# A change to a kernel

A Trainium2 kernel in raw Bass. Each change is traced through the code before it is run; then its result is given, and at the end why.

## The inputs

From the reference program:

~~~python
D_MODEL = 1024
BATCH = 1
SEQ = 512
DEPTH = 2
DEC_BATCH = 1
DEC_SEQ = 64
PAST_LEN = 1024
CHUNK = 64
N_PREV_CHUNKS = 8
N_BAND = N_PREV_CHUNKS + 1
BAND_ROWS = N_PREV_CHUNKS * CHUNK
D_MIX = D_MODEL
HEADS_A = 8
HEAD_DIM_A = 64
WIDTH_A = HEADS_A * HEAD_DIM_A
HEADS_R = 4
HEAD_DIM_R = 128
WIDTH_R = HEADS_R * HEAD_DIM_R
N_PROJ = 3 * WIDTH_A + 4 * WIDTH_R
REL_CLIP = 2 * CHUNK
D_FF = -(-8 * D_MODEL // (3 * 256)) * 256
ROPE_BASE = 10000.0
RMS_EPS = 1e-6
GN_EPS = 1e-5
NEG_INF = -1e30
kernel_name = "hybrid_band_attn_retention_stream_step"
_drawn_inputs = setup_inputs
def setup_inputs(seed: int = 0) -> dict:
    key = jax.random.key(seed)
    ks = jax.random.split(key, 16)
    a_rows = min(BAND_ROWS, PAST_LEN)
    nrm = lambda k, shape, s: jax.random.normal(k, shape, jnp.float32) * s
    return {
        "x_prompt": nrm(ks[0], (BATCH, SEQ, D_MODEL), 1.0),
        "x_sample": nrm(ks[1], (DEC_BATCH, DEC_SEQ, D_MODEL), 1.0),
        "cache_a_k": nrm(ks[2], (DEPTH, DEC_BATCH, a_rows, HEADS_A, HEAD_DIM_A), 1.0),
        "cache_a_v": nrm(ks[3], (DEPTH, DEC_BATCH, a_rows, HEADS_A, HEAD_DIM_A), 1.0),
        "state_ret": nrm(ks[4], (DEPTH, DEC_BATCH, HEADS_R, HEAD_DIM_R, HEAD_DIM_R), 0.5),
        "norm_mix": 1.0 + nrm(ks[5], (DEPTH, D_MODEL), 0.02),
        "w_in": nrm(ks[6], (DEPTH, D_MODEL, N_PROJ), D_MODEL ** -0.5),
        "q_norm": 1.0 + nrm(ks[7], (DEPTH, HEAD_DIM_A), 0.02),
        "k_norm": 1.0 + nrm(ks[8], (DEPTH, HEAD_DIM_A), 0.02),
        "rel_table": nrm(ks[9], (DEPTH, HEADS_A, 2 * REL_CLIP + 1), 0.1),
        "ret_norm": 1.0 + nrm(ks[10], (DEPTH, WIDTH_R), 0.02),
        "w_out": nrm(ks[11], (DEPTH, D_MIX, D_MODEL), D_MIX ** -0.5),
        "norm_ffn": 1.0 + nrm(ks[12], (DEPTH, D_MODEL), 0.02),
        "w_gate": nrm(ks[13], (DEPTH, D_MODEL, D_FF), D_MODEL ** -0.5),
        "w_up": nrm(ks[14], (DEPTH, D_MODEL, D_FF), D_MODEL ** -0.5),
        "w_down": nrm(ks[15], (DEPTH, D_FF, D_MODEL), D_FF ** -0.5),
    }
def setup_inputs(seed=0):
    import zlib
    import numpy as np
    out = dict(_drawn_inputs(seed))
    spreads = {}
    factors = {'q_norm': 8.0,
     'k_norm': 2.693,
     'rel_table': 4.834,
     'ret_norm': 4.476,
     'norm_ffn': 2.759,
     'cache_a_k': 8.0,
     'cache_a_v': 8.0}
    for name, (base, spread) in spreads.items():
        noise = np.random.default_rng([zlib.crc32(name.encode()), seed]).standard_normal(out[name].shape)
        drawn = base * np.exp(spread * noise) if base else spread * noise
        out[name] = __import__('jax').numpy.asarray(drawn.astype(out[name].dtype))
    for name, factor in factors.items():
        out[name] = (out[name] * factor).astype(out[name].dtype)
    return out
~~~

## The kernel

This version passes the check below. Parts that the changes do not touch are left out, as marked.

~~~python
import concourse.bass as bass
from concourse import mybir
from contextlib import ExitStack
F32 = mybir.dt.float32
F32R = mybir.dt.float32r
ALU = mybir.AluOpType
ACT = mybir.ActivationFunctionType
P = 128
DEPTH = 2
D = 1024
KD = D // P
SEQ, DEC = 512, 64
TOK = SEQ + DEC
HALF = TOK // 2
QT = SEQ // P
TT = QT + 1
HA, DA = 8, 64
HR, DR = 4, 128
WA, WR = HA * DA, HR * DR
CHUNK = 64
REL = 128
DFF = 2816
GROUPS = 2
FT = DFF // P // GROUPS
U_IN = (3 * WA + 4 * WR) // P
U_OUT = D // P
U_LAYER = U_IN + U_OUT + GROUPS * U_OUT
# ... lines 28 to 30 left out
RING = 2
STRIP = 5 * P
LINE = STRIP + P - 1
GAINS = 2 * KD + 2 + WR // P
EV = RING + KD
# ... lines 36 to 47 left out
C_EPS = C_ONE + 1
C_ALL = C_EPS + 2
def gamma(h):
    return 1.0 - 2.0 ** (-5.0 - h)
def tok(t):
    return slice(t * P, t * P + rows(t))
def rows(t):
    return P if t < QT else DEC
# ... lines 56 to 60 left out
    return bass.AP(tensor=ap.tensor, offset=ap.offset + step * (n - 1), ap=dims)
def build(nc, x_prompt, x_sample, cache_k, cache_v, state_in, norm_mix, w_in, q_norm, k_norm, rel_table,
# ... lines 63 to 65 left out
    with ctx:
        ROW = TOK * 4
        base = (nc.sbuf_base + 31) // 32 * 32
        A_X = base
        A_MIX = A_X + KD * ROW
        A_SH = A_MIX + 2 * KD * ROW
        A_W = A_SH + 2 * KD * ROW + 2 * FT * ROW
# ... lines 73 to 77 left out
        def place(name, shape, dt, at):
            return nc.alloc_sbuf_tensor_at(name, shape, dt, offset=at)
        nc.alloc_sbuf_tensor("arena", [P, (A_MISC - base) // 4], F32)
        x = place("x", [P, KD, TOK], F32, A_X)
        mix = place("mix", [P, KD, 2, TOK], F32R, A_MIX)
# ... lines 83 to 107 left out
        st_out = place("st_out", [P, RING, 2, DR], F32, A_SH + 7168)
        stage = place("stage", [P, TT, D], F32, A_SH)
        HROW = HALF * 4
        sums_a = place("sums_a", [P, 4, KH, 2, HALF], F32R, A_SH)
        sums_b = place("sums_b", [P, 3, KH, 2, HALF], F32R, A_MIX)
        A_ACT = A_SH + 2 * KD * ROW
        act = place("act", [P, FT, 2, TOK], F32R, A_ACT)
        ffn_sq = place("ffn_sq", [P, 3, TOK], F32, A_ACT)
        h_f = place("h_f", [P, KH + 2, TOK], F32, A_ACT + 3 * ROW)
        t_f = place("t_f", [P, 4, KH, HALF], F32, A_ACT + (5 + KH) * ROW)
# ... lines 118 to 123 stand in the diff
        A_RAW2 = A_MIX + 2 * KD * ROW - 4 * SLOT
        assert A_LO + 6 * SLOT <= A_ATT and 3 * KH * 2 * HROW <= 2 * KD * ROW - 4 * SLOT
        raw_of = [place(f"raw_of{i}", [P, KD, P], F32, A_W + 2 * SLOT * i) for i in range(RING)]
        hi_of = [place(f"hi_of{i}", [P, KD, P], F32R, A_HI + 4 * SLOT * i) for i in range(RING)]
        lo_of = [place(f"lo_of{i}", [P, KD, P], F32R, A_LO + 4 * SLOT * i) for i in range(RING)]
        DOWN_AT = 6 * SLOT - UNIT
        raw_down = [place(f"raw_down{i}", [P, FT, P], F32, at) for i, at in enumerate((A_RAW2, A_W))]
        hi_down = [place(f"hi_down{i}", [P, FT, P], F32R, A_HI + DOWN_AT * i) for i in range(RING)]
        lo_down = [place(f"lo_down{i}", [P, FT, P], F32R, A_LO + DOWN_AT * i) for i in range(RING)]
# ... lines 133 to 145 left out
        def sb(name, shape, dt=F32):
            return ctx.enter_context(nc.sbuf_tensor(name, shape, dt))
        cst = sb("cst", [P, C_ALL])
        row_f = sb("row_f", [P, TOK])
# ... lines 150 to 154 left out
        o_tok = place("o_tok", [P, RING, TT, P], F32, A_ATT + RING * 2 * SEQ * 4)
        sc_dec = sc.rearrange("p r a b -> p r (a b)")
        strip_odd = place("strip_odd", [P, 2, STRIP], F32, A_STRIP)
        strips = (strip_even, strip_odd)
# ... lines 159 to 165 stand in the diff
        least = sb("least", [P, RING, 2])
        sums = sb("sums", [P, RING, 2])
        rsum = sb("rsum", [P, RING, 2])
        bn = sb("bn", [P, TT, 6])
        mv = sb("mv", [P, TT, 2])
        gnr = sb("gnr", [P, TT])
        gni = sb("gni", [P, TT])
        ps = ctx.enter_context(nc.psum_tensor("ps", [P, 8, 512], F32))
        def sem(name):
            return ctx.enter_context(nc.semaphore(name))
        raw_loaded = [sem(f"raw_loaded{s}") for s in range(RING)]
        hi_done, lo_done, w_used, evacuated = sem("hi_done"), sem("lo_done"), sem("w_used"), sem("evacuated")
        ident_in, const_in, gains_in, gains_ps, gains_set, gain_cur = (sem(n) for n in (
# ... lines 179 to 185 stand in the diff
            "rms_stat", "rms_root", "rms_inv", "rms_bcast", "rms_row"))
        rope_rows = sem("rope_rows")
        qk_masked = sem("qk_masked")
        qk_stat, qk_root, qk_inv, qk_hi, qk_lo, qk_bcast, qk_normed = (sem(n) for n in (
            "qk_stat", "qk_root", "qk_inv", "qk_hi", "qk_lo", "qk_bcast", "qk_normed"))
        ret_ready, tok_ps, tok_evac, g_silu = (sem(n) for n in ("ret_ready", "tok_ps", "tok_evac", "g_silu"))
        ka_out, va_out = sem("ka_out"), sem("va_out")
        strip_loaded = [sem(f"strip_loaded{s}") for s in range(RING)]
        strip_masked = sem("strip_masked")
        kc_loaded = sem("kc_loaded")
        vc_loaded = [sem(f"vc_loaded{s}") for s in range(RING)]
        kct_ps, kct_evac = sem("kct_ps"), sem("kct_evac")
        s_ps, biased, exped, sums_inv, p_scaled, pt_ps, pt_out, pv_done = (sem(n) for n in (
            "s_ps", "biased", "exped", "sums_inv", "p_scaled", "pt_ps", "pt_out", "pv_done"))
        qbd_zero, qbd_ready, spread_in_sb, spread_set = sem("qbd_zero"), sem("qbd_ready"), sem("spread_in_sb"), sem("spread_set")
        ot_out, ot_hi, ot_lo = sem("ot_out"), sem("ot_hi"), sem("ot_lo")
        dmask_loaded = [sem(f"dmask_loaded{s}") for s in range(RING)]
        state_loaded = sem("state_loaded")
        kd_ps, kd_evac, r_ps, decayed, sv_done, qd_ready = (sem(n) for n in (
            "kd_ps", "kd_evac", "r_ps", "decayed", "sv_done", "qd_ready"))
        bn_parts, bn_done, gn_root, gn_inv, gn_normed, or_ps, or_done, or_hi, or_lo = (sem(n) for n in (
            "bn_parts", "bn_done", "gn_root", "gn_inv", "gn_normed", "or_ps", "or_done", "or_hi", "or_lo"))
        st_ps, st_sum, st_swapped, st_done = (sem(n) for n in ("st_ps", "st_sum", "st_swapped", "st_done"))
        st_stored = [sem(f"st_stored{s}") for s in range(RING)]
        gate_silu, act_f, act_hi, act_lo = (sem(n) for n in ("gate_silu", "act_f", "act_hi", "act_lo"))
        h_scaled, h_set, t_set, b_hi, b_lo = (sem(n) for n in ("h_scaled", "h_set", "t_set", "b_hi", "b_lo"))
        pair_loaded = [sem(f"pair_loaded{s}") for s in range(RING)]
        w_summed, f_hi_done, f_lo_done, products = (sem(n) for n in ("w_summed", "f_hi_done", "f_lo_done", "products"))
        p1_out, p15_made, p16_made, c11_out, c12_made, c21_made, c22_made, gate_scaled, down_scaled = (sem(n) for n in (
            "p1_out", "p15_made", "p16_made", "c11_out", "c12_made", "c21_made", "c22_made", "gate_scaled", "down_scaled"))
        passed = {e.engine: sem(f"passed_{i}") for i, e in enumerate((nc.gpsimd, nc.scalar, nc.vector, nc.tensor, nc.sync))}
        y_ps, y_out = sem("y_ps"), sem("y_out")
        y_copied = [sem(f"y_copied{i}") for i in range(2)]
        block = ctx.enter_context(nc.Block())
        ident = cst[:, C_ID:C_ID + P]
        cos, sin = cst[:, C_COS:C_COS + SEQ], cst[:, C_SIN:C_SIN + SEQ]
        def dense(s):
            return ps[:, 2 * s:2 * s + 2, 0:HALF]
        def halves(ap):
            return ap.rearrange("p (a b) -> p a b", a=2)
        def head_rows(h):
            return slice(DA * (h % 2), DA * (h % 2) + DA)
        def x_count(l, which):
            return U_LAYER * l + (RING if which == 0 else U_IN + EV)
# ... lines 230 to 234 left out
        FIRST_DOWN = U_IN + U_OUT
        BANK_1, BANK_5, BANK_6 = 4, 5, (3, 0)
        OPERAND = {name: (sums_a, i) for i, name in enumerate(("B11", "B21", "B22", "T1"))}
# ... lines 238 to 240 left out
        FACTOR_OF = {"A11": "B11", "A12": "B21", "A22": "T4", "S1": "T1", "S2": "T2", "S3": "T3", "S4": "B22"}
        class Pair:
# ... lines 243 to 253 left out
            def at(self, name):
# ... lines 255 to 279 left out
            return 4 + t % (4 if group < 2 else 3)
        def half_bank(i):
            return i % 2 if i < FIRST_R else 6 + i % 2
# ... lines 283 to 306 stand in the diff
                for s in range(2):
                    load_out(0, s)
                sp.wait_ge(tok_evac, 3 * TT * l + TT)
                sp.dma_start(nv_prompt[l, 0].rearrange("(t p) h d -> p t (h d)", p=P), va[:, 0:QT, :]).then_inc(va_out, 16)
                sp.dma_start(nv_sample[l, 0].rearrange("p h d -> p (h d)"), va[0:DEC, QT, :]).then_inc(va_out, 16)
                for s in range(2):
                    load_out(2, s)
                wait_apart(sp, (evacuated, U_LAYER * l + U_IN + EV + 1))
# ... lines 315 to 321 left out
                for g in range(GROUPS):
# ... lines 323 to 325 left out
                    before = U_LAYER * l + (FIRST_DOWN + U_OUT * (g - 1) + RING)
# ... lines 327 to 330 left out
                    def load_next(n):
                        old = n.prev().prev()
                        wait_apart(sp, (f_lo_done, made + n.prev().at("A22") + 1))
                        wait_apart(sp, (w_summed, summed + old.count(4, 4)))
                        for i, w in enumerate((w_gate, w_up)):
                            load_pair(n, i, w)
                    if g:
                        wait_apart(sp, (lo_done, before + U_OUT))
                        for i, w in enumerate((w_gate, w_up)):
                            load_pair(Pair(0, 0, g), i, w)
                    if g == 0:
                        wait_apart(sp, (w_used, before + U_OUT))
                    else:
                        wait_apart(sp, (lo_done, before + U_OUT - 1))
# ... lines 345 to 356 left out
                    def load_down(c, s):
                        load(s, U_LAYER * l + c + (FIRST_DOWN + U_OUT * g + s),
                             w_down[l].rearrange("(g k p) n -> g p k n", g=GROUPS, p=P)[g, :, :, bass.ds((c + s) * P, P)], raw_down)
                    for s in range(2):
                        wait_apart(sp, (f_lo_done, made + (LAST.at("A22") if s == 0 else G_PROD - 1) + 1))
                        wait_apart(sp, (w_summed, summed + 4 * (FT - 1 + s)))
                        load_down(0, s)
# ... lines 364 to 375 stand in the diff
                sp.wait_ge(st_stored[s], 2 * 16 * HR // RING * DEPTH)
# ... lines 377 to 386 stand in the diff
                    if p >= RING:
                        wait_apart(pool, (biased, NA * l + TT * (p - RING + 1)))
                    for hh in range(2):
                        window = lines[bass.ds(l * HA + 2 * p + hh, 1), 0:STRIP]
                        src = bass.AP(tensor=window.tensor, offset=window.offset, ap=[[1, P], [1, STRIP]])
# ... lines 392 to 409 left out
                wait_apart(pool, (w_used, U_LAYER * l + RING + 1))
# ... lines 411 to 423 left out
                nc.gpsimd.memset(qbd[DA:P, :, 0:DA], 0.0).then_inc(qbd_zero, 1)
# ... lines 425 to 440 left out
        def _(eng):
            def hi(slot, count, n, dst, src):
                eng.wait_ge(raw_loaded[slot], count)
                eng.wait_ge(w_used, n + 1)
                nc.scalar.activation(dst[slot][:], src[slot][:], ACT.Copy).then_inc(hi_done, 1)
            def norm_in(l, which, dst, k):
                eng.wait_ge(evacuated, x_count(l, which) + k + 1)
                nc.scalar.activation(dst[:, k, 0, :], x[:, k, :], ACT.Copy,
                                     scale=gain[:, which * KD + k:which * KD + k + 1]).then_inc(h_hi, 1)
            def square_in(l, which, sq, k):
                eng.wait_ge(evacuated, x_count(l, which) + k + 1)
                nc.scalar.activation(sq[:, k, :], x[:, k, :], ACT.Square).then_inc(sq_done, 1)
            def rms_sqrt(l, which):
# ... lines 454 to 456 left out
                nc.scalar.activation(root[0:DEC, QT:TT], ps[0:DEC, 6, QT:TT], ACT.Sqrt, scale=1.0 / D,
                                     bias=cst[0:DEC, C_EPS:C_EPS + 1]).then_inc(rms_root, 1)
            def tok_copy(l, group, dst, t):
                eng.wait_ge(tok_ps, 3 * TT * l + TT * group + t + 1)
                nc.scalar.activation(dst[0:rows(t), t, :], ps[0:rows(t), tok_bank(group, t), :], ACT.Copy).then_inc(tok_evac, 1)
            at = 0
            for src in (norm_mix, norm_ffn, ret_norm):
                n = DEPTH * src.shape[1] // P
                eng.dma_start(gain_rows[at:at + n, :], src.rearrange("l (k p) -> (l k) p", p=P)).then_inc(gains_in, 16)
                at += n
            for src in (q_norm, k_norm):
                for half in range(2):
# ... lines 469 to 488 stand in the diff
                for n in range(8):
                    if n >= 3:
                        unit_hi(n + 1)
                    eng.wait_ge(evacuated, U_LAYER * l + n + EV + 1)
                    nc.scalar.activation(mix_sq[:, n, :], qk[:, n, :], ACT.Square).then_inc(sq_done, 1)
                unit_hi(9)
                unit_hi(10)
# ... lines 496 to 499 left out
                nc.scalar.activation(qk_root_col[:, SEQ:TOK], ps[:, 7, 0:DEC], ACT.Sqrt, scale=1.0 / DA,
                                     bias=cst[:, C_EPS:C_EPS + 1]).then_inc(qk_root, 1)
# ... lines 502 to 504 left out
                nc.scalar.activation(spread_r[:], spread[:], ACT.Copy).then_inc(spread_set, 1)
                eng.wait_ge(qk_inv, l + 1)
                nc.scalar.activation(qk_hi_row[:], qk_col, ACT.Copy).then_inc(qk_hi, 1)
# ... lines 508 to 518 left out
                def cache_keys(p):
                    eng.wait_ge(kct_ps, HA // 2 * l + p + 1)
                    nc.scalar.activation(kc_t[:], ps[:, 7, :], ACT.Copy).then_inc(kct_evac, 1)
                def attn_out(p):
# ... lines 523 to 525 left out
                    nc.scalar.activation(q_rev[:, p, SEQ:TOK], backwards(ps[:, 7, 0:DEC], DEC), ACT.Copy).then_inc(ot_out, 1)
                def probs_out(k):
# ... lines 528 to 531 left out
                    if t < QT:
                        w = P * (t + 1)
                        nc.scalar.activation(pt[:, k % 2, :, 0:w], ps[:, 4:6, 0:w], ACT.Copy).then_inc(pt_out, 1)
                    else:
                        nc.scalar.activation(pt[:, k % 2, 0, :], ps[:, 4, :], ACT.Copy)
                        nc.scalar.activation(pt[0:DEC, k % 2, 1, 0:P], ps[0:DEC, 5, 0:P], ACT.Copy).then_inc(pt_out, 1)
# ... lines 538 to 658 left out
                for g in range(GROUPS):
# ... lines 660 to 675 left out
                    def act_high(n):
                        wait_apart(eng, (act_f, nth + n.count(1, 1)))
                        nc.scalar.activation(act[:, bass.ds(n.count(1, 0), 1), 0, :].rearrange("p a b -> p (a b)"), work[:, 2, :],
                                             ACT.Copy).then_inc(act_hi, 1)
                    def down_hi(c, s, free=None):
                        if free is not None:
                            eng.wait_ge(products, free)
                        hi(s, 8 * U_LAYER * l + 8 * c + (8 * (FIRST_DOWN + U_OUT * g) + 16),
                           U_LAYER * l + c + (FIRST_DOWN + U_OUT * g + s), hi_down, raw_down)
# ... lines 685 to 724 left out
                    down_hi(0, 0, made + LAST.at("S1") + 1)
                    corner_11(LAST)
                    act_high(LAST.prev())
# ... lines 728 to 740 stand in the diff
                dve.wait_ge(hi_done, n + RING + 1)
                nc.vector.tensor_tensor(dst[slot][:], src[slot][:], high[slot][:].bitcast(F32), ALU.subtract).then_inc(lo_done, 1)
            def projected(n):
                dve.wait_ge(w_used, n + RING + 1)
            def scaled(n, s, dst):
                projected(n)
                nc.vector.tensor_tensor(halves(dst), dense(s), halves(row_f[:]), ALU.mult).then_inc(evacuated, 1)
            def norm_lo(l, which, dst, k):
                dve.wait_ge(h_hi, KD * l + k + 1)
                nc.vector.scalar_tensor_tensor(dst[:, k, 1, :], x[:, k, :], gain[:, which * KD + k:which * KD + k + 1],
                                               dst[:, k, 0, :].bitcast(F32), ALU.mult, ALU.subtract).then_inc(h_lo, 1)
            def add_square(l, which, sq, k):
                dve.wait_ge(sq_done, 3 * KD * l + 2 * KD * which + k + 1)
                if k > 1:
                    dve.wait_ge(sq_sum, 2 * (KD - 1) * l + (KD - 1) * which + k - 1)
                nc.vector.tensor_tensor(sq[:, 0, :], sq[:, 0, :], sq[:, k, :], ALU.add).then_inc(sq_sum, 1)
# ... lines 757 to 760 left out
            def rms_rows(l, which):
                dve.wait_ge(rms_bcast, 2 * l + which + 1)
                nc.vector.tensor_copy(row_f[:, 0:SEQ], ps[:, 7, :])
                nc.vector.tensor_copy(row_f[:, SEQ:TOK], ps[:, 6, P:P + DEC]).then_inc(rms_row, 1)
# ... lines 765 to 770 stand in the diff
            nc.vector.tensor_scalar(line[:, 0:far], line[:, 2 * TOK + 2 * REL:2 * TOK + 2 * REL + 1].to_broadcast([DEPTH * HA, far]),
# ... lines 772 to 803 stand in the diff
                rms_rows(l, 0)
                for n in range(2):
                    scaled(U_LAYER * l + n, n % 2, qk[:, n, :])
                projected(U_LAYER * l + 2)
                nc.vector.tensor_tensor(halves(qk[:, 2, :]), ps[:, 4:6, 0:HALF], halves(row_f[:]), ALU.mult).then_inc(evacuated, 1)
                dve.wait_ge(const_in, 16)
                for dst, table in ((rcos, cos), (rsin, sin)):
                    nc.vector.tensor_tensor(dst[:, 0:SEQ], row_f[:, 0:SEQ], table, ALU.mult)
                    last = nc.vector.tensor_tensor(dst[:, SEQ:TOK], row_f[:, SEQ:TOK], table[:, 0:DEC], ALU.mult)
# ... lines 813 to 822 left out
                nc.vector.tensor_scalar(qk_masked_row, qk_hi_row[:].bitcast(F32), cst[:, C_MASK + 1:C_MASK + 2], None,
                                        ALU.mult).then_inc(qk_masked, 1)
                dve.wait_ge(qk_masked, l + 1)
                nc.vector.scalar_tensor_tensor(qk_part[:], qk_col, cst[:, C_MASK:C_MASK + 1], qk_masked_row,
                                               ALU.mult, ALU.add).then_inc(qk_lo, 1)
                def half_unit(i):
# ... lines 829 to 836 left out
                    if n < FIRST_HALF + 8:
# ... lines 838 to 842 left out
                        nc.vector.tensor_tensor(vt[H:P, 0, c], bank[0:H, :], rsin[0:H, c], ALU.mult).then_inc(out, 1)
                        dve.wait_ge(*(out, U_LAYER * l + n + EV + 1) if half else (out, UNITS_H * l + n - FIRST_HALF + 1))
                        nc.vector.tensor_tensor(dst, dst, vt[:, 0, c], ALU.add).then_inc(ret_ready, 1)
                    else:
# ... lines 847 to 850 left out
                        nc.vector.tensor_tensor(dst, bank, row_f[:, c], ALU.mult).then_inc(out, 1)
# ... lines 852 to 1067 left out
                def weight_sum(g, n, name):
# ... lines 1069 to 1072 left out
                    if not n.first:
                        wait_apart(dve, (f_lo_done, G_PROD * group_no(l, g) + n.prev().at(name) + 1))
# ... lines 1075 to 1088 left out
                for c in range(U_OUT):
# ... lines 1090 to 1098 left out
                    if c == U_OUT - 1:
# ... lines 1100 to 1103 left out
                        sum_lo(0, slice(KH - 1, KH), 2)
# ... lines 1105 to 1108 left out
                            operand_sums_34(c - KH)
                        operand_lo(c)
                        if c:
                            add_late_square(c)
# ... lines 1113 to 1119 stand in the diff
                    first = Pair(0, 0, g)
                    LAST = Pair(0, FT - 1, g)
                    def product_done(n, name):
                        dve.wait_ge(products, made + n.at(name) + 1)
# ... lines 1124 to 1149 left out
                    def corner_21(n):
                        dve.wait_ge(products, made + (n.next().at("A22") + 1 if n is not LAST else G_PROD))
                        nc.vector.tensor_tensor(work[:, 1, 0:HALF], ps[:, BANK_6[n.par], 0:HALF], p1_f[:, n.par, :], ALU.add).then_inc(c21_made, 1)
                    def scale_gate(n):
                        ours(c11_out, n)
                        ours(c12_made, n)
                        nc.vector.tensor_tensor(work[:, 0, :], work[:, 0, :], row_f[:], ALU.mult).then_inc(gate_scaled, 1)
                    def gate_up(n):
# ... lines 1158 to 1162 left out
                        nc.vector.tensor_tensor(work[:, 2, :], work[:, 1, :], work[:, 0, :], ALU.mult).then_inc(act_f, 1)
# ... lines 1164 to 1237 left out
                    def down_lo(c, s):
                        lo(s, U_LAYER * l + c + (FIRST_DOWN + U_OUT * g + s), lo_down, raw_down, hi_down)
                    def add_down(c, s):
                        add_scaled(U_LAYER * l + c + (FIRST_DOWN + U_OUT * g + s), s, c + s,
                                   group_no(l, g) * U_OUT + c + (s + 1))
# ... lines 1243 to 1247 left out
                    down_lo(0, 0)
                    corner_22(LAST)
                    act_low(LAST.prev())
                    corner_12(LAST)
                    scale_gate(LAST)
                    corner_21(LAST)
# ... lines 1254 to 1271 stand in the diff
            def weights(part, slot, nk):
                return ((hi_of, lo_of) if nk == KD else (hi_down, lo_down))[part][slot]
            def passes(bank, slot, k, nk, src):
                for i, (w, part) in enumerate(PASSES):
                    for half in range(2):
                        last = nc.tensor.matmul(ps[:, bank + half, 0:HALF], weights(w, slot, nk)[:, k, :],
                                                src[:, k, part, HALF * half:HALF * half + HALF],
                                                start=k == 0 and i == 0, stop=k == nk - 1 and i == 2)
                return last
            def unit(n, slot, nk, src, ready=None, bank=None, midway=None):
                pe.wait_ge(lo_done, n + RING + 1)
                if bank is None:
                    pe.wait_ge(evacuated, n + EV - 1)
                    bank = 2 * slot
                for k in range(nk):
                    if ready:
                        ready(k)
                    if midway and k == nk // 2:
                        midway()
                    last = passes(bank, slot, k, nk, src)
                last.then_inc(w_used, 1)
            def rms_sums(l, which, sq):
                pe.wait_ge(const_in, 16)
                pe.wait_ge(sq_sum, (KD - 1) * (2 * l + which + 1))
                for t in range(TT):
                    last = nc.tensor.matmul(ps[0:rows(t), 6, t:t + 1], sq[:, 0, tok(t)], cst[:, C_ONE:C_ONE + 1],
                                            start=True, stop=True)
                last.then_inc(rms_stat, 1)
            def rms_spread(l, which):
                pe.wait_ge(rms_inv, 2 * l + which + 1)
                for t in range(TT):
                    r = rows(t)
                    dst = ps[:, 7, tok(t)] if t < QT else ps[:, 6, P:P + DEC]
                    last = nc.tensor.transpose(dst, inv[0:r, t:t + 1].to_broadcast([r, P]), ident[0:r, 0:r])
                last.then_inc(rms_bcast, 1)
            def to_tokens(l, group, tiles, some=range(TT)):
                for t in some:
                    before = [u for u in range(t) if tok_bank(group, u) == tok_bank(group, t)]
                    if before:
                        wait_apart(pe, (tok_evac, 3 * TT * l + TT * group + before[-1] + 1))
                    for j in range(4):
# ... lines 1313 to 1327 stand in the diff
                for t in range(TT):
                    r = rows(t)
# ... lines 1330 to 1338 stand in the diff
                def mix_ready(k):
                    pe.wait_ge(h_lo, KD * l + k + 1)
                def in_units(a, b):
                    with pe.Fori(a // 2, b // 2) as n2:
# ... lines 1343 to 1351 stand in the diff
                in_unit(8, 0)
                pe.wait_ge(const_in, 16)
                pe.wait_ge(sq_done, 3 * KD * l + 2 * KD)
                for part in (slice(0, SEQ), slice(SEQ, TOK)):
                    for i in range(2):
                        for c in range(4):
                            out = ps[SELW * c:SELW * c + SELW, 6, :] if part.stop == SEQ else ps[SELW * c:SELW * c + SELW, 7, 0:DEC]
                            last = nc.tensor.matmul(out, cst[:, C_SEL + SELW * i:C_SEL + SELW * i + SELW],
                                                    mix_sq[:, c + 4 * i, part], start=i == 0, stop=i == 1)
# ... lines 1361 to 1363 left out
                def half_unit(i):
                    n, half = FIRST_HALF + i // 2, i % 2
                    if half == 0:
                        pe.wait_ge(lo_done, U_LAYER * l + n + RING + 1)
                    if i < 2:
                        pe.wait_ge(evacuated, U_LAYER * l + n - 2 + EV + 1)
                    elif half == 0:
                        pe.wait_ge(half_out, UNITS_H * l + n - FIRST_HALF)
                    else:
                        pe.wait_ge(evacuated, U_LAYER * l + n - 1 + EV + 1)
# ... lines 1374 to 1378 left out
                    last.then_inc(w_used if half else half_ps, 1)
# ... lines 1380 to 1387 left out
                for i in range(PRE):
                    half_unit(i)
                    if i == 0:
                        pe.wait_ge(evacuated, U_LAYER * l + 11 + EV + 1)
# ... lines 1392 to 1590 left out
                for g in range(GROUPS):
# ... lines 1592 to 1594 left out
                    before = U_LAYER * l + (FIRST_DOWN + U_OUT * g)
                    def product(n, name, index, bank, start, *waits):
# ... lines 1597 to 1599 left out
                        tile, at = OPERAND[FACTOR_OF[name]]
# ... lines 1601 to 1627 left out
                    def steps(n, after_first=False):
# ... lines 1629 to 1632 left out
                        product(n, "S2", n.at("S2"), bank, True, *waits)
# ... lines 1634 to 1639 left out
                    with pe.Fori(1, FT // 2) as i2:
                        for off in (1, 2):
                            steps(Pair(i2, off, g))
                    corner_product(LAST, G_PROD - 1)
                    def act_ready(k):
                        pe.wait_ge(act_lo, nth + k + 1)
                    pe.wait_ge(c21_made, nth + FT - 1)
# ... lines 1647 to 1665 stand in the diff
    ("nk_sample", (DEPTH, 1, DEC, HA, DA)), ("nv_sample", (DEPTH, 1, DEC, HA, DA)), ("ns_sample", (DEPTH, 1, HR, DR, DR)),
]
def tables():
    import numpy as np
# ... lines 1670 to 1673 left out
    c = np.zeros((P, C_ALL))
# ... lines 1675 to 1707 left out
def kernel(x_prompt, x_sample, cache_a_k, cache_a_v, state_ret, norm_mix, w_in, q_norm, k_norm, rel_table,
# ... lines 1709 to 1713 left out
    const, spread, decay = tables()
# ... lines 1715 to 1724 left out
~~~

## The check

Each version is built for the chip and then run in the instruction-level simulator with its race detector on. The run must end, and the outputs must be finite and agree with the reference within bounds. A version can fail by a data race, a semaphore race, a deadlock, NaN or inf, wrong values, a read of memory that it has not written, or a refusal by the build. The simulator fills memory that was never written with NaN and refuses most reads of bytes that still belong to an earlier tile.

## Change 1, to the kernel above

~~~diff
--- before.py
+++ after.py
@@ -118,6 +118,7 @@
         A_FIRST = A_ACT + (5 + 3 * KH) * ROW
         assert A_FIRST + 2 * KD * P * 4 <= A_ACT + 2 * FT * ROW
         mix_sq = qk_ret
+        next_sq = place("next_sq", [P, KD, TOK], F32, A_SH)
         SLOT = KH * P * 4
         A_HI = A_W + 4 * SLOT
         A_LO = A_HI + 6 * SLOT
@@ -159,7 +160,7 @@
         qd = sb("qd", [P, RING, DEC])
         qk_masked_row, qk_root_col, qk_col = work[:, 0, :], work[:, 1, :], work[:, 2, :]
         gain_rows = pt[0:DEPTH * GAINS, 0, 0, 0:P]
-        gains = sb("gains", [P, DEPTH + 1, GAINS])
+        gains = sb("gains", [P, DEPTH, GAINS])
         gain = sb("gain", [P, GAINS])
         root = sb("root", [P, TT])
         inv = sb("inv", [P, TT])
@@ -179,7 +180,8 @@
             "ident_in", "const_in", "gains_in", "gains_ps", "gains_set", "gain_cur"))
         rel_in, line_made, line_out = sem("rel_in"), sem("line_made"), sem("line_out")
         x_ps, x_tail = sem("x_ps"), sem("x_tail")
-        x_in = [sem(f"x_in{s}") for s in range(2)]
+        x_in = [sem(f"x_in{s}") for s in range(KD // 2)]
+        warm_set = sem("warm_set")
         h_hi, h_lo, sq_done, sq_sum = sem("h_hi"), sem("h_lo"), sem("sq_done"), sem("sq_sum")
         half_ps, half_out = sem("half_ps"), sem("half_out")
         rms_stat, rms_root, rms_inv, rms_bcast, rms_row = (sem(n) for n in (
@@ -283,24 +285,27 @@
         @block.sync
         def _(sp):
             sp.dma_start(cst[:, C_ID:C_ID + P], const[:, C_ID:C_ID + P]).then_inc(ident_in, 16)
-            for s in range(2):
-                c = slice(D // 2 * s, D // 2 * s + D // 2)
-                sp.dma_start(stage[:, 0:QT, c], x_prompt[0].rearrange("(t p) d -> p t d", p=P)[:, :, c]).then_inc(x_in[s], 16)
-                sp.dma_start(stage[0:DEC, QT, c], x_sample[0][:, c]).then_inc(x_in[s], 16)
             def load(slot, n, src, dst, also=0):
                 sp.wait_ge(hi_done, n + 1 + also)
                 sp.wait_ge(lo_done, n + 1 + also)
                 sp.dma_start(dst[slot][:], src).then_inc(raw_loaded[slot], 16)
+            def load_in(l, c, s, also=0):
+                load(s, U_LAYER * l + c + s,
+                     w_in[l].rearrange("(k p) n -> p k n", p=P)[:, :, bass.ds((c + s) * P, P)], raw_of, also)
+            for s in range(KD // 2):
+                c = slice(2 * P * s, 2 * P * s + 2 * P)
+                sp.dma_start(stage[:, 0:QT, c], x_prompt[0].rearrange("(t p) d -> p t d", p=P)[:, :, c]).then_inc(x_in[s], 16)
+                sp.dma_start(stage[0:DEC, QT, c], x_sample[0][:, c]).then_inc(x_in[s], 16)
+                if s == 0:
+                    load_in(0, 0, 0, also=1)
             for l in range(DEPTH):
-                def load_in(c, s, also=0):
-                    load(s, U_LAYER * l + c + s,
-                         w_in[l].rearrange("(k p) n -> p k n", p=P)[:, :, bass.ds((c + s) * P, P)], raw_of, also)
-                load_in(0, 0, also=1)
-                load_in(0, 1)
+                if l:
+                    load_in(l, 0, 0, also=1)
+                load_in(l, 0, 1)
                 with sp.Fori(1, U_IN // 2) as c2:
                     c = 2 * c2
                     for s in range(2):
-                        load_in(c, s)
+                        load_in(l, c, s)
                 def load_out(c, s):
                     load(s, U_LAYER * l + FIRST_OUT + c + s,
                          w_out[l].rearrange("(k p) n -> p k n", p=P)[:, :, bass.ds((c + s) * P, P)], raw_of)
@@ -364,12 +369,13 @@
                     with sp.Fori(1, U_OUT // 2) as c2:
                         for s in range(2):
                             load_down(2 * c2, s)
-            for t in range(TT):
-                for copied in y_copied:
-                    sp.wait_ge(copied, t + 1)
-                dst = y_prompt[0, tok(t), :] if t < QT else y_sample[0]
-                sp.dma_start(dst, stage[0:rows(t), t, :]).then_inc(y_out, 16)
-            sp.wait_ge(y_out, 16 * TT)
+            for c in range(KD):
+                cols = slice(P * c, P * c + P)
+                sp.wait_ge(y_copied[0], c + 1)
+                sp.dma_start(y_prompt[0].rearrange("(t p) d -> p t d", p=P)[:, :, cols], stage[:, 0:QT, cols]).then_inc(y_out, 16)
+                sp.wait_ge(y_copied[1], c + 1)
+                sp.dma_start(y_sample[0][:, cols], stage[0:DEC, QT, cols]).then_inc(y_out, 16)
+            sp.wait_ge(y_out, 2 * 16 * KD)
             sp.wait_ge(ka_out, 32 * DEPTH)
             sp.wait_ge(va_out, 32 * DEPTH)
             for s in range(RING):
@@ -377,10 +383,10 @@
         @block.gpsimd
         def _(pool):
             pool.dma_start(work[0:DEPTH * HA, 2, 0:2 * REL + 1], rel_table.rearrange("l h r -> (l h) r")).then_inc(rel_in, 16)
+            pool.wait_ge(raw_loaded[0], 16)
+            pool.dma_start(cst[:, P:C_ALL], const[:, P:C_ALL]).then_inc(const_in, 16)
             pool.wait_ge(line_made, 1)
             pool.dma_start(lines[:, 0:LINE], work[0:DEPTH * HA].rearrange("p a b -> p (a b)")[:, 0:LINE]).then_inc(line_out, 16)
-            pool.wait_ge(raw_loaded[0], 16)
-            pool.dma_start(cst[:, P:C_ALL], const[:, P:C_ALL]).then_inc(const_in, 16)
             pool.wait_ge(line_out, 16)
             for l in range(DEPTH):
                 def load_strips(p):
@@ -469,20 +475,23 @@
                     eng.dma_start(gain_rows[at:at + DEPTH, DA * half:DA * half + DA], src).then_inc(gains_in, 16)
                 at += DEPTH
             eng.sem_inc(hi_done, RING)
+            def in_hi(l, n):
+                hi(n % 2, 16 * (U_LAYER // 2) * l + 16 * (n // 2 + 1), U_LAYER * l + n, hi_of, raw_of)
             for k in range(KD):
                 eng.wait_ge(x_ps, k + 1)
                 nc.scalar.activation(x[:, k, SEQ:TOK], ps[:, 5 + 2 * (k % 2), 0:DEC], ACT.Copy).then_inc(x_tail, 1)
-            eng.wait_ge(x_tail, KD)
+                if k == 0:
+                    eng.wait_ge(gain_cur, 1)
+                if k == 1:
+                    in_hi(0, 0)
+                eng.wait_ge(x_tail, k + 1)
+                norm_in(0, 0, mix, k)
+            in_hi(0, 1)
+            for k in range(KD):
+                square_in(0, 0, mix_sq, k)
             for l in range(DEPTH):
                 def unit_hi(n):
-                    hi(n % 2, 16 * (U_LAYER // 2) * l + 16 * (n // 2 + 1), U_LAYER * l + n, hi_of, raw_of)
-                unit_hi(0)
-                eng.wait_ge(gain_cur, l + 1)
-                for k in range(KD):
-                    norm_in(l, 0, mix, k)
-                unit_hi(1)
-                for k in range(KD):
-                    square_in(l, 0, mix_sq, k)
+                    in_hi(l, n)
                 unit_hi(2)
                 rms_sqrt(l, 0)
                 unit_hi(3)
@@ -728,13 +737,34 @@
                     silu(LAST)
                     act_high(LAST)
                     down_hi(0, 1, made + LAST.at("S4") + 1)
-                    with eng.Fori(1, U_OUT // 2) as c2:
-                        for s in range(2):
-                            down_hi(2 * c2, s)
-            for t in range(TT):
-                eng.wait_ge(y_ps, t + 1)
-                nc.scalar.activation(stage[0:rows(t), t, 0:D // 2], ps[0:rows(t), 2 * (t % 2), :],
-                                     ACT.Copy).then_inc(y_copied[0], 1)
+                    if g + 1 < GROUPS:
+                        with eng.Fori(1, U_OUT // 2) as c2:
+                            for s in range(2):
+                                down_hi(2 * c2, s)
+                        continue
+                    def y_copy(c):
+                        b, cols = 4 + 2 * (c % 2), slice(P * c, P * c + P)
+                        eng.wait_ge(y_ps, c + 1)
+                        nc.scalar.activation(stage[:, 0:QT, cols], ps[:, b, :].rearrange("p (t n) -> p t n", t=QT),
+                                             ACT.Copy).then_inc(y_copied[0], 1)
+                        if c + 1 < KD:
+                            nc.scalar.activation(stage[0:DEC, QT, cols], ps[0:DEC, b + 1, 0:P], ACT.Copy).then_inc(y_copied[1], 1)
+                    for c in range(U_OUT):
+                        if c + 2 < U_OUT:
+                            down_hi(c // 2 * 2 + 2, c % 2)
+                        if l + 1 < DEPTH:
+                            if c == 0:
+                                eng.wait_ge(gain_cur, l + 2)
+                            norm_in(l + 1, 0, mix, c)
+                            square_in(l + 1, 0, next_sq, c)
+                            if c == U_OUT - 2:
+                                in_hi(l + 1, 0)
+                        elif c:
+                            y_copy(c - 1)
+                    if l + 1 < DEPTH:
+                        in_hi(l + 1, 1)
+                    else:
+                        y_copy(U_OUT - 1)
         @block.vector
         def _(dve):
             def lo(slot, n, dst, src, high):
@@ -765,6 +795,31 @@
                 dve.wait_ge(rms_row, 2 * l + which + 1)
             dve.sem_inc(lo_done, RING)
             dve.sem_inc(evacuated, RING)
+            nc.vector.memset(row_f[:], 0.0).then_inc(warm_set, 1)
+            def in_lo(l, n):
+                lo(n % 2, U_LAYER * l + n, lo_of, raw_of, hi_of)
+            dve.wait_ge(gains_ps, 1)
+            at = 0
+            for dst, n, factor in ((0, KD, 1.0), (KD, KD, 1.0), (2 * KD + 2, WR // P, 1.0),
+                                   (2 * KD, 1, -(DA ** -0.5)), (2 * KD + 1, 1, 1.0)):
+                cols = ps[:, 2, at:at + DEPTH * n].rearrange("p (l g) -> p l g", l=DEPTH)
+                last = nc.vector.tensor_scalar(gains[:, 0:DEPTH, dst:dst + n], cols, factor, None, ALU.mult)
+                at += DEPTH * n
+            last.then_inc(gains_set, 1)
+            dve.wait_ge(gains_set, 1)
+            nc.vector.tensor_copy(gain[:], gains[:, 0, :]).then_inc(gain_cur, 1)
+            dve.wait_ge(gain_cur, 1)
+            for k in range(KD):
+                dve.wait_ge(x_ps, k + 1)
+                nc.vector.tensor_copy(x[:, k, 0:SEQ], ps[:, 4 + 2 * (k % 2), :]).then_inc(evacuated, 1)
+                if k:
+                    if k == 2:
+                        in_lo(0, 0)
+                    norm_lo(0, 0, mix, k - 1)
+            norm_lo(0, 0, mix, KD - 1)
+            in_lo(0, 1)
+            for k in range(1, KD):
+                add_square(0, 0, mix_sq, k)
             dve.wait_ge(rel_in, 16)
             line = work[0:DEPTH * HA].rearrange("p a b -> p (a b)")
             far = LINE - (2 * REL - 1)
@@ -772,32 +827,9 @@
                                     -1.0, None, ALU.mult)
             nc.vector.tensor_scalar(line[:, far:LINE], backwards(line[:, 2 * TOK + 1:2 * TOK + 2 * REL], 2 * REL - 1),
                                     -1.0, None, ALU.mult).then_inc(line_made, 1)
-            nc.vector.memset(gains[:, DEPTH, :], 0.0)
-            for k in range(KD):
-                b = 4 + 2 * (k % 2)
-                if k == KD // 2:
-                    dve.wait_ge(gains_ps, 1)
-                    at = 0
-                    for dst, n, factor in ((0, KD, 1.0), (KD, KD, 1.0), (2 * KD + 2, WR // P, 1.0),
-                                           (2 * KD, 1, -(DA ** -0.5)), (2 * KD + 1, 1, 1.0)):
-                        cols = ps[:, 0, at:at + DEPTH * n].rearrange("p (l g) -> p l g", l=DEPTH)
-                        last = nc.vector.tensor_scalar(gains[:, 0:DEPTH, dst:dst + n], cols, factor, None, ALU.mult)
-                        at += DEPTH * n
-                    last.then_inc(gains_set, 1)
-                    dve.wait_ge(gains_set, 1)
-                    nc.vector.tensor_copy(gain[:], gains[:, 0, :]).then_inc(gain_cur, 1)
-                dve.wait_ge(x_ps, k + 1)
-                nc.vector.tensor_copy(x[:, k, 0:SEQ], ps[:, b, :]).then_inc(evacuated, 1)
             for l in range(DEPTH):
                 def unit_lo(n):
-                    lo(n % 2, U_LAYER * l + n, lo_of, raw_of, hi_of)
-                dve.wait_ge(gain_cur, l + 1)
-                unit_lo(0)
-                for k in range(KD):
-                    norm_lo(l, 0, mix, k)
-                unit_lo(1)
-                for k in range(1, KD):
-                    add_square(l, 0, mix_sq, k)
+                    in_lo(l, n)
                 unit_lo(2)
                 rms_invert(l, 0)
                 unit_lo(3)
@@ -1113,7 +1145,8 @@
                     if c == U_OUT - 2:
                         first_pair_lo(0, FIRST_PAIRS[0][2:4])
                 dve.wait_ge(h_set, KD * l + KD)
-                nc.vector.tensor_copy(gain[:], gains[:, bass.ds(l + 1, 1), :].rearrange("p a b -> p (a b)")).then_inc(gain_cur, 1)
+                if l + 1 < DEPTH:
+                    nc.vector.tensor_copy(gain[:], gains[:, l + 1, :]).then_inc(gain_cur, 1)
                 for g in range(GROUPS):
                     made = G_PROD * group_no(l, g)
                     nth = FT * group_no(l, g)
@@ -1254,18 +1287,30 @@
                     gate_up(LAST)
                     act_low(LAST)
                     down_lo(0, 1)
-                    add_down(0, 0)
-                    with dve.Fori(1, U_OUT // 2) as c2:
-                        c = 2 * c2
-                        down_lo(c, 0)
-                        add_down(c - 2, 1)
-                        down_lo(c, 1)
-                        add_down(c, 0)
-                    if g + 1 == GROUPS:
-                        add_down(U_OUT - 2, 1)
-            for t in range(TT):
-                dve.wait_ge(y_ps, t + 1)
-                nc.vector.tensor_copy(stage[0:rows(t), t, D // 2:D], ps[0:rows(t), 2 * (t % 2) + 1, :]).then_inc(y_copied[1], 1)
+                    if g + 1 < GROUPS:
+                        add_down(0, 0)
+                        with dve.Fori(1, U_OUT // 2) as c2:
+                            c = 2 * c2
+                            down_lo(c, 0)
+                            add_down(c - 2, 1)
+                            down_lo(c, 1)
+                            add_down(c, 0)
+                        continue
+                    for c in range(U_OUT):
+                        add_down(c // 2 * 2, c % 2)
+                        if c + 2 < U_OUT:
+                            down_lo(c // 2 * 2 + 2, c % 2)
+                        if l + 1 < DEPTH:
+                            if c == U_OUT - 2:
+                                in_lo(l + 1, 0)
+                            norm_lo(l + 1, 0, mix, c)
+                            if c + 1 == U_OUT:
+                                in_lo(l + 1, 1)
+                            if c:
+                                add_square(l + 1, 0, next_sq, c)
+            c = KD - 1
+            dve.wait_ge(y_ps, KD)
+            nc.vector.tensor_copy(stage[0:DEC, QT, P * c:P * c + P], ps[0:DEC, 5 + 2 * (c % 2), 0:P]).then_inc(y_copied[1], 1)
         @block.tensor
         def _(pe):
             PASSES = ((0, 0), (0, 1), (1, 0))
@@ -1313,15 +1358,17 @@
                         last = nc.tensor.transpose(ps[0:rows(t), tok_bank(group, t), P * j:P * j + P], tiles[:, j, tok(t)], ident)
                     last.then_inc(tok_ps, 1)
             pe.sem_inc(w_used, RING)
+            pe.wait_ge(warm_set, 1)
+            for i in range(8):
+                nc.tensor.matmul(ps[:, 7, 0:2 * P], row_f[:, 0:P], row_f[:, 0:2 * P], start=True, stop=True)
             pe.wait_ge(ident_in, 16)
-            for k in range(KD):
+            pe.wait_ge(gains_in, 16 * 7)
+            n = DEPTH * GAINS
+            nc.tensor.transpose(ps[:, 2, 0:n], gain_rows, ident[0:n, 0:n]).then_inc(gains_ps, 1)
+            def x_tiles(k):
                 b = 4 + 2 * (k % 2)
-                if k == KD // 2:
-                    pe.wait_ge(gains_in, 16 * 7)
-                    n = DEPTH * GAINS
-                    nc.tensor.transpose(ps[:, 0, 0:n], gain_rows, ident[0:n, 0:n]).then_inc(gains_ps, 1)
-                if k % (KD // 2) == 0:
-                    pe.wait_ge(x_in[k // (KD // 2)], 32)
+                if k % 2 == 0:
+                    pe.wait_ge(x_in[k // 2], 32)
                 if k >= 2:
                     pe.wait_ge(evacuated, RING + k - 1)
                     pe.wait_ge(x_tail, k - 1)
@@ -1330,9 +1377,15 @@
                     dst = ps[:, b, tok(t)] if t < QT else ps[:, b + 1, 0:DEC]
                     last = nc.tensor.transpose(dst, stage[0:r, t, P * k:P * k + P], ident[0:r, 0:r])
                 last.then_inc(x_ps, 1)
-            pe.wait_ge(gains_set, 1)
-            pe.wait_ge(evacuated, EV)
-            pe.wait_ge(x_tail, KD)
+            for k in range(3):
+                x_tiles(k)
+            pe.wait_ge(lo_done, RING + 1)
+            for k in range(KD):
+                pe.wait_ge(h_lo, k + 1)
+                last = passes(0, 0, k, KD, mix)
+                if k + 3 < KD:
+                    x_tiles(k + 3)
+            last.then_inc(w_used, 1)
             for l in range(DEPTH):
                 def in_unit(n, slot, ready=None):
                     unit(U_LAYER * l + n, slot, KD, mix, ready)
@@ -1343,9 +1396,10 @@
                         n = 2 * n2
                         for s in range(2):
                             in_unit(n + s, s)
-                in_unit(0, 0, mix_ready)
+                if l:
+                    in_unit(0, 0, mix_ready)
                 in_unit(1, 1)
-                rms_sums(l, 0, mix_sq)
+                rms_sums(l, 0, next_sq if l else mix_sq)
                 unit(U_LAYER * l + 2, 0, KD, mix, bank=4, midway=lambda: rms_spread(l, 0))
                 in_unit(3, 1)
                 in_units(4, 8)
@@ -1647,19 +1701,27 @@
                     unit(before, 0, FT, act, act_ready)
                     pe.wait_ge(c21_made, nth + FT)
                     unit(before + 1, 1, FT, act)
-                    with pe.Fori(1, U_OUT // 2) as c2:
-                        c = 2 * c2
-                        for s in range(2):
-                            unit(U_LAYER * l + c + (FIRST_DOWN + U_OUT * g + s), s, FT, act)
-            pe.wait_ge(evacuated, DEPTH * U_LAYER + EV)
-            for t in range(TT):
-                if t >= 2:
-                    for copied in y_copied:
-                        pe.wait_ge(copied, t - 1)
-                for k in range(KD):
-                    b = 2 * (t % 2) + k // 4
-                    last = nc.tensor.transpose(ps[0:rows(t), b, P * (k % 4):P * (k % 4) + P], x[:, k, tok(t)], ident)
-                last.then_inc(y_ps, 1)
+                    if (l + 1, g + 1) < (DEPTH, GROUPS):
+                        with pe.Fori(1, U_OUT // 2) as c2:
+                            c = 2 * c2
+                            for s in range(2):
+                                unit(U_LAYER * l + c + (FIRST_DOWN + U_OUT * g + s), s, FT, act)
+                        continue
+                    def y_tiles(c):
+                        b = 4 + 2 * (c % 2)
+                        pe.wait_ge(evacuated, before + EV + c + 1)
+                        if c >= 2:
+                            for copied in y_copied:
+                                pe.wait_ge(copied, c - 1)
+                        for t in range(TT):
+                            dst = ps[:, b, tok(t)] if t < QT else ps[0:DEC, b + 1, 0:P]
+                            last = nc.tensor.transpose(dst, x[:, c, tok(t)], ident)
+                        last.then_inc(y_ps, 1)
+                    y_tiles(0)
+                    for c in range(2, U_OUT):
+                        unit(before + c, c % 2, FT, act)
+                        y_tiles(c - 1)
+                    y_tiles(U_OUT - 1)
 OUTPUTS = [
     ("y_prompt", (1, SEQ, D)), ("y_sample", (1, DEC, D)),
     ("nk_prompt", (DEPTH, 1, SEQ, HA, DA)), ("nv_prompt", (DEPTH, 1, SEQ, HA, DA)), ("ns_prompt", (DEPTH, 1, HR, DR, DR)),
~~~

### Trace

1. Hunks in order.
- New alias `next_sq` at A_SH, [P, 8, 576] F32.
- `gains` loses its third row.
- `x_in` becomes four semaphores; `warm_set` is new.
- SP: x arrives in four column pairs, with weight 0 loaded after the first. `load_in` takes l. Output goes out per column block c, in two DMAs.
- Pool: the constants DMA precedes the line DMA.
- ACT: layer 0's norm is interleaved with the x tails, through `in_hi`. The last down group of a layer also does the next layer's norm and squares, or `y_copy`.
- DVE: `row_f` memset, gains read from PSUM bank 2, norm_lo interleaved, line built later. The last gain copy is dropped, the down tail is unrolled, and one final tail copy increments `y_copied[1]`.
- PE: warm matmuls in bank 7, x transposes interleaved with unit 0, layer 1 squares from `next_sq`, `y_tiles` interleaved with the last down units.

2. `next_sq` occupies A_SH up to 18432 bytes. `sums_a` lies there too (FFN operands). Can ACT's `square_in(1, 0, next_sq, 0)` hit a live product operand? It waits `evacuated` >= 52+2+1 = 55. Down unit 44 of layer 0 raises it to 10+45 = 55, and PE issued every product before that unit. MATMULs complete in program order (the Trainium skill's TensorE page), so these operands are free. The pool loads behind `wait_apart(pool, (w_used, U_LAYER * l + RING + 1))` are left out, so whether they reach A_SH before `rms_sums(1, 0, next_sq)` cannot be told.

3. `gains` row 2 is gone. The copy is guarded by `if l + 1 < DEPTH`, so only rows 0 and 1 are read. `gain_cur` ends at 2, and the printed waits ask for 1 and `l + 2` = 2. Closed.

4. Startup loads: `load_in(0, 0, 0, also=1)` waits both counters >= 2, which the `sem_inc` of RING gives. Slot 1 waits >= 2 as well. The const DMA waits `raw_loaded[0]` 16, with no dependence on DVE. The line now follows the squares on DVE. Those need `sq_done`, hence weights 0 and 1 and x, none of which needs the line. No cycle there. How later writers of `work` wait for `line_out` is left out.

5. x trips.
- PE runs x_tiles 0, 1, 2. The third needs `evacuated` 3 and `x_tail` 1. DVE copies x0 after the gains. ACT copies tail 0, waits `gain_cur` 1, and does norm_in 0 (`evacuated` 3).
- At k=1 ACT does tail 1, in_hi(0,0), norm_in 1. DVE at k=2 has `x_ps` 3, then in_lo (`hi_done` 3), then norm_lo 1.
- PE then has `lo_done` 3 and `h_lo` 1, runs pass 0, and x_tiles(3) needs `evacuated` 4 and `x_tail` 2, both met.
- Middle: pass 3 needs `h_lo` 4, which DVE gives after `x_ps` 5; x_tiles(4) ran after pass 1.
- Last: pass 7 needs norm_lo 7, after `x_ps` 8 from x_tiles(7), run after pass 4.
No deadlock.

6. Startup banks. Warm matmuls write bank 7 and later transposes there are on the same engine; `row_f` is written by the memset that raises `warm_set`. Gains use bank 2. Unit 1 writes banks 2 and 3 after `pe.wait_ge(evacuated, n + EV - 1)` = 10, which follows `dve.wait_ge(gains_set, 1)`. Each x bank is reused only after `evacuated` RING+k-1 and `x_tail` k-1, covering both readers. Unit 0 uses banks 0 and 1, so its open group shares no bank with the transposes.

7. Next-layer weights. KH's line is left out; taking KH = KD/2 = 4, SLOT is 2048. raw_down[0] covers A_MIX+28672 to 34304, across mix k=6 and 7. The first of those writes follows evacuation of down unit 6, the last user of that slot. `load_in(1, 0, 0, also=1)` waits 54 in `hi_done` and `lo_done`, meaning all 52 units of layer 0, so raw_down[1] at A_W is free. in_hi(1,0) waits `w_used` 53, i.e. unit 50, the last user of hi_down[0]. ACT places it after down_hi of unit 7 (c=5), and DVE has down_lo of unit 7 at c=5. Orders agree.

8. Square counts: `sq_done` for layer 1 starts at 24 and `sq_sum` for `rms_sums(1, 0)` is 21. Program order in both engines keeps 8 mix, 8 qk, 8 ffn per layer. Closed.

9. Output. `y_tiles(c)` uses banks 4,5 for even c and 6,7 for odd c. Its copy guard is `pe.wait_ge(copied, c - 1)`: c=2 waits 1, c=7 waits 6. At c=7 that proves copies 0 to 5 only.

10. Who increments `y_copied[1]`? ACT does for c=0..6, because of `if c + 1 < KD`. DVE does for c=7, after `dve.wait_ge(y_ps, KD)`. Is ACT's tail copy of c=6 ordered before DVE's increment? `y_ps` 8 follows y_tiles(7), which waits `evacuated` and 6 on both copy semaphores. ACT's y_copy(6) waits `y_ps` 7 and then runs a 512-wide copy before its tail copy. Nothing else on DVE waits on ACT here.

11. So after `y_copied[1]` = 6, both ACT's seventh increment (c=6) and DVE's (c=7) can be outstanding, in either order. SP waits `sp.wait_ge(y_copied[1], c + 1)` = 7 at c=6, then sends `stage[0:DEC, QT, cols]` of block 6. If DVE arrives first, the 7 is met without block 6's tail being written. The preceding wait `y_copied[0]` >= 7 proves only ACT's wide copy; the tail activation is issued after it. Thus one wait can be met by two different increments from unordered engines. The total of 8 at c=7 is sound, since both are then needed.

12. Remaining: the operands of the final copies are legal, with ACT and DVE reading PSUM into SBUF. At c=7 ACT reads bank 6 and DVE bank 7, and c=6 uses 4 and 5, so no bank collides. `y_out` totals 2·16·8 = 256, matching the wait.

13. Ranking: the unordered increments of `y_copied[1]` exist structurally on every schedule, whatever the actual timing. The same spot is a possible data race on `stage` block 6, but it is the semaphore whose count is ambiguous, so a semaphore race is the expected report. The unseen pool loads near A_SH remain the lesser risk. Forecast: the version is expected to fail with a semaphore race at the output tail.

Verdict before the run: it fails with a semaphore race (chance of passing: 8 in 100).

### Result

The version failed with a semaphore race.

~~~text
SemaphoreRace: DVE (I-7410) increments semaphore 227:y_copied1 from 7 to 8 and is not ordered after SP (I-788)'s wait for it >= 7, which can be met by Activation (I-3300) (incremented it to 7) and also by this update: on hardware the wait may pass after either.
~~~

## Trying a fix

Step 11 found this: SP's I-788 is the `y_copied[1]` wait for 7 at c=6, Activation's I-3300 the block 6 tail, DVE's I-7410 the block 7 tail. A repair must order DVE's increment after Activation's seventh; one DVE wait does so without a new semaphore.

~~~diff
--- before.py
+++ after.py
@@ -1311,4 +1311,5 @@
             c = KD - 1
             dve.wait_ge(y_ps, KD)
+            dve.wait_ge(y_copied[1], KD - 1)
             nc.vector.tensor_copy(stage[0:DEC, QT, P * c:P * c + P], ps[0:DEC, 5 + 2 * (c % 2), 0:P]).then_inc(y_copied[1], 1)
         @block.tensor
~~~

DVE now increments `y_copied[1]` only after Activation's seven increments, so SP's wait for 7 implies that block 6's tail is written, and the total stays 8. Activation's seventh increment needs `y_ps` 7 and nothing from DVE's tail, so no cycle arises. PE's largest wait, 6, precedes `y_ps` 8. A race hidden in the left-out loads near A_SH remains possible, but the message stands at the very end of the run. Chance of passing: 88 in 100.

The patched version passed the check.

The run confirms that the one added wait ends the race; the version was not run on a chip. It cures the fault: the seventh increment is now always ACT's. It gives up the overlap of DVE's block 7 tail copy with ACT's block 6 tail. "A repair must order DVE's increment after Activation's seventh" is too strong: an increment ordered after SP's wait, or on its own semaphore, would also be safe. `y_copied[0]` has one incrementer.

## Why change 1 failed

An increment that a wait did not count, but that could meet it in place of one that it counted, is safe only when it is ordered after the wait or after the increments that the wait counted. Before the change each `y_copied` semaphore had one engine as its incrementer, so program order supplied that. The change split `y_copied[1]` between two engines.

The unpatched version could give wrong output on a chip (it was not run there): if DVE's increment comes before ACT's tail copy is done, SP can send `stage[0:DEC, QT, cols]` of block 6 too early and `y_sample` can get stale data.

The trace in hindsight. The trace's forecast was right, by the right cause. Steps 9 to 11 decided it and hold.

Step 4's "no dependence on DVE" is too strong: the weight load behind `raw_loaded[0]` waits for `lo_done` 2, which `dve.sem_inc(lo_done, RING)` gives at DVE's start. Its finding of no cycle stands.

Step 7 took a value for KH whose line is left out; step 2 and step 4 left the Pool loads and the later writers of `work` open. The patched version keeps that code and passes the check, which settles those doubts for the simulator only. The possible race on `stage` block 6 in step 13 is closed by the same wait, because SP's wait for 7 now implies that ACT's tail copy is done.

To carry over. When a change lets a second engine increment a semaphore, check for each wait on it that every increment which the wait does not count, but that could meet it in place of one that it counted, is ordered after the wait or after the increments that the wait counted. A guard two blocks back leaves the one before it open.
